# A change to a kernel

A Trainium2 kernel in Tile. Each change is traced through the code before it is run; then its result is given, and at the end why.

## The inputs

From the reference program:

~~~python
D_MODEL = 1024
BATCH = 1
SEQ = 256
DEPTH = 1
CHUNK = 64
Q_BLOCK = 128
D_A = D_MODEL // 2
N_A = 64
H_A = D_A // N_A
LORA_W = max(32, int(round(1.8 * D_A ** 0.5 / 32)) * 32)
LORA_A = max(32, int(round(1.8 * D_A ** 0.5 / 32)) * 32)
LORA_G = max(32, int(round(0.6 * D_A ** 0.8 / 32)) * 32)
LNX_EPS = 64e-5
D_B = D_MODEL // 2
HD_B = 64
H_B = D_B // HD_B
D_FF = ((8 * D_MODEL // 3 + 255) // 256) * 256
RMS_EPS = 1e-6
SHIFT_COLS = 3 * D_A + LORA_W + LORA_A + LORA_G
FOX_COLS = 3 * D_B + H_B
IN_COLS = SHIFT_COLS + FOX_COLS + 2 * D_MODEL
GRID_W = 64
CTX_LEN = 256
RET_HEADS = 4
RET_DK = 256
RET_DV = 512
RET_CHUNK = 128
FOURIER_GROUPS = 4
FOURIER_DG = 256
D_FF_2 = 2816
ROPE_BASE = 10000.0
EPS = 1e-6
N_MOD = 9
RET_QK = RET_HEADS * RET_DK
RET_V = RET_HEADS * RET_DV
FOURIER_W = FOURIER_GROUPS * FOURIER_DG
IN_COLS_2 = 2 * RET_QK + 2 * RET_V + FOURIER_W + 2 * D_MODEL
_drawn_inputs = setup_inputs
def setup_inputs(seed=0):
    out = dict(first_inputs(seed))
    for name, value in second_inputs(seed + 1).items():
        if name != "x":
            out[name + "_2"] = value
    return out
def setup_inputs(seed=0):
    import zlib
    import numpy as np
    out = dict(_drawn_inputs(seed))
    spreads = {}
    factors = {'rwkv_w_up': 8.0,
     'rwkv_a0': 5.093,
     'rwkv_k_k': 4.852,
     'rwkv_k_a': 3.773,
     'rwkv_lnx_g': 4.125,
     'rwkv_lnx_b': 8.0,
     'fox_q_norm': 7.586,
     'fox_k_norm': 8.0,
     'ffn2_norm': 2.987,
     'c_ctx_2': 3.62,
     'b_ada_2': 3.15,
     'norm_ffn1_2': 8.0,
     'norm_mix_2': 8.0,
     'ret_gn_w_2': 25.451,
     'norm_ffn2_2': 30.2,
     'norm_final_2': 8.094}
    for name, (base, spread) in spreads.items():
        noise = np.random.default_rng([zlib.crc32(name.encode()), seed]).standard_normal(out[name].shape)
        drawn = base * np.exp(spread * noise) if base else spread * noise
        out[name] = __import__('jax').numpy.asarray(drawn.astype(out[name].dtype))
    for name, factor in factors.items():
        out[name] = (out[name] * factor).astype(out[name].dtype)
    return out
~~~

## The kernel

This version passes the check below. Parts that the changes do not touch are left out, as marked.

~~~python
import math
from contextlib import ExitStack
from functools import partial
from itertools import chain
import numpy as np
import concourse.bass as bass
import concourse.tile as tile
from concourse import mybir
F32 = mybir.dt.float32
F32R = mybir.dt.float32r
U32 = mybir.dt.uint32
AF = mybir.ActivationFunctionType
ALU = mybir.AluOpType
AX = mybir.AxisListType
P = 128
S = 256
D = 1024
DFF = 2816
EPS = 1e-6
LNX_EPS = 64e-5
H_A, N_A = 8, 64
DECAY_C = math.exp(-0.5)
NEG = -1.0e30
WB = 4
FM = 0
W1, W2, W3 = 0, 0, 0
LV = 0b1010101
FOX = 1
GR = 2
MB = 5
F1 = 0.75
F2 = 0.25
ROWS = {}
# ... lines 34 to 39 left out
NROWS = _r
CONST = {}
# ... lines 42 to 46 left out
NCONST = _c
def _consts():
    t = np.zeros((P, NCONST), np.float64)
    def put(name, a, p0=0):
        c, k = CONST[name]
        assert a.shape[1] == k, (name, a.shape)
        t[p0:p0 + a.shape[0], c:c + k] = a
# ... lines 54 to 70 left out
        c, _ = CONST["diff"]
        t[:, c + n * S:c + (n + 1) * S] = ii - jj
    row = np.repeat(np.arange(4, dtype=np.float32), 64)
    col = np.tile(np.arange(64, dtype=np.float32), 4)
# ... lines 75 to 80 left out
def _dft():
    j = np.arange(256)
    th = 2 * np.pi * ((j[:, None] * j[None, :]) % 256) / 256
    return np.concatenate([np.cos(th), np.sin(th), np.cos(th), -np.sin(th)], 1).astype(np.float32) / np.float32(16)
# ... lines 85 to 98 left out
def prep(inp):
    g = {k: np.ascontiguousarray(np.asarray(v)) for k, v in inp.items()}
    def sq(n):
        return g[n][0] if g[n].ndim == 3 else g[n]
    rows = np.zeros((NROWS, P), np.float32)
    def put(name, v, w=P):
        r, k = ROWS[name]
        v = np.asarray(v).reshape(k, -1)
        rows[r:r + k, :v.shape[1]] = v
# ... lines 108 to 123 left out
    put("qn", np.tile(g["fox_q_norm"][0], 2))
    put("kn", np.tile(g["fox_k_norm"][0], 2))
# ... lines 126 to 135 left out
    out = {
        "x": g["x"][0], "ctx": g["ctx_2"][0], "rows": rows, "cst": _consts(), "dft": _dft(), "msk": _masks(),
        "lora": lora.reshape(P, 1536), "fbias": g["fox_f_bias"], "decays": np.concatenate([g["decay_fwd_2"], g["decay_bwd_2"]], 1),
        "lnx_g": g["rwkv_lnx_g"], "lnx_b": g["rwkv_lnx_b"], "final_norm": g["final_norm"][None], "norm_final": g["norm_final_2"][None],
        "gn_w": g["ret_gn_w_2"], "b_ada": g["b_ada_2"], "w_ada": sq("w_ada_2"),
        "f1w1": sq("ffn1_w1"), "f1w3": sq("ffn1_w3"), "f1w2": sq("ffn1_w2"),
        "f2w1": sq("ffn2_w1"), "f2w3": sq("ffn2_w3"), "f2w2": sq("ffn2_w2"),
        "w_in": win, "rproj": sq("rwkv_proj"), "fproj": sq("fox_proj"), "w_out": sq("w_out"),
        "g1w13": sq("w13_ffn1_2"), "g1w2": sq("w2_ffn1_2"), "g2w13": sq("w13_ffn2_2"), "g2w2": sq("w2_ffn2_2"),
        "qk2": qk, "win2": win2[:, 2048:], "pret": sq("p_ret_2"), "pfour": sq("p_four_2"), "w_out2": sq("w_out_2"),
    }
    return {k: np.ascontiguousarray(v) for k, v in out.items()}
def unit(gen):
    for y in gen:
        if y:
            return
class Kernel:
    def __init__(self, es, tc, A):
        self.tc, self.nc, self.A, self.es = tc, tc.nc, A, es
        pool = lambda **kw: es.enter_context(tc.tile_pool(**kw))
        self.pers = pool(name="pers", bufs=1)
        self.wp = pool(name="wp", bufs=1)
        self.xp = pool(name="xp", bufs=1)
        self.sp = pool(name="sp", bufs=2)
        self.mm = pool(name="mm", bufs=MB, space=bass.MemoryType.PSUM)
        self.sm = pool(name="sm", bufs=8 - MB, space=bass.MemoryType.PSUM)
        self.filler = None
        self.midway = False
        self.micro = []
        self.credit = 0.0
    def scope(self, name, side=None, bufs=1):
        return self.tc.tile_pool(name=name, bufs=bufs, side=side)
    def acc(self):
        return self.mm.tile([P, 512], F32, tag="mm", name="acc")
    def ps(self):
        return self.sm.tile([P, 512], F32, tag="sm", name="ps")
    def dump(self, name, ap):
        if "dbg_" + name in self.A:
            self.nc.sync.dma_start(out=self.A["dbg_" + name], in_=ap)
    def copy(self, out, in_, scale=1.0):
        self.nc.scalar.activation(out, in_, AF.Copy, scale=scale)
    def step(self):
        if self.filler is None:
            return 1
        try:
            y = next(self.filler)
        except StopIteration:
            self.filler = None
            y = 1
        self.midway = y == 0
        return y
    def fill(self, n):
        while n > 0 and self.filler is not None:
            n -= self.step()
    def fill_mm(self, n=1):
        for _ in range(n):
            self.step()
    def settle(self):
        while self.midway:
            self.step()
    def run(self, gen, rate=0.0, other=None):
        for y in gen:
            if y == 0 and self.micro:
                self.micro.pop(0)()
            self.credit += rate * y
            while self.credit >= 1.0:
                self.credit -= 1.0
                if other is None:
                    self.fill(1)
                else:
                    unit(other)
    def split(self, hi, lo, src):
        self.copy(hi, src)
        self.nc.vector.tensor_sub(lo, src, hi.bitcast(F32))
    def wraw(self, src, k0, nk, c0, n):
        raw = self.wp.tile([P, 2048], F32, tag="raw", name="raw", bufs=3)
        rv = raw[:, :nk * n].rearrange("p (k c) -> p k c", k=nk)
        self.nc.sync.dma_start(out=rv, in_=src[k0 * P:(k0 + nk) * P, c0:c0 + n].rearrange("(k p) c -> p k c", p=P))
        return rv
    def weights(self, src, k0, nk, c0, n, per):
        raw = self.wraw(src, k0, nk, c0, n).rearrange("p k c -> p (k c)")
        for h in range(0, nk, per):
            m = min(per, nk - h)
            hi = self.wp.tile([P, 1024], F32R, tag="whi", name="whi", bufs=WB)
            lo = self.wp.tile([P, 1024], F32R, tag="wlo", name="wlo", bufs=WB)
            self.split(hi[:, :m * n], lo[:, :m * n], raw[:, h * n:(h + m) * n])
            yield [(k0 + h + i, hi[:, i * n:(i + 1) * n], lo[:, i * n:(i + 1) * n]) for i in range(m)]
    @staticmethod
    def plan(nk, n):
        per = max(1, 1024 // n)
        if n > 256:
            per = min(per, 2)
        return min(nk, 2 * per), min(nk, per)
    def mm3(self, acc, xh, xl, wh, wl, start, stop):
        mm = self.nc.tensor.matmul
        mm(acc, lhsT=xh, rhs=wh, start=start, stop=False)
        yield 0
        mm(acc, lhsT=xh, rhs=wl, start=False, stop=False)
        yield 0
        mm(acc, lhsT=xl, rhs=wh, start=False, stop=stop)
        yield 0
    def lin(self, accs, X, kx, src, wk0, nk, c0, n, tail=0):
        u, per = self.plan(nk, n)
        held = []
        def mms(part, toks):
            for k, wh, wl in part:
                i = k - wk0
                for t in toks:
                    c = slice(t * P, (t + 1) * P)
                    yield from self.mm3(accs[t][:, :n], X[0][:, kx + i, c], X[1][:, kx + i, c], wh, wl, i == 0, i == nk - 1)
        halves = math.ceil(nk / per)
        done = 0
        for k0 in range(0, nk, u):
            for part in self.weights(src, wk0 + k0, min(u, nk - k0), c0, n, per):
                done += 1
                if done > halves - tail:
                    held.append(part)
                    for _ in mms(part, (0,)):
                        pass
                else:
                    yield from mms(part, (0, 1))
            if not held:
                yield 1
        if held:
            for part in held:
                for _ in mms(part, (1,)):
                    pass
            yield 1
    def linT(self, outs, X, src, c0, n, nk=8, widths=None):
        u, per = self.plan(nk, n)
        mm = self.nc.tensor.matmul
        for k0 in range(0, nk, u):
            for part in self.weights(src, k0, min(u, nk - k0), c0, n, per):
                for f, o in enumerate(outs):
                    w = widths[f] if widths else P
                    f0 = sum(widths[:f]) if widths else f * P
                    first = f % 2 == 0 or widths is not None
                    last = f % 2 == 1 or f == len(outs) - 1 or widths is not None
                    for k, wh, wl in part:
                        a, b = wh[:, f0:f0 + w], wl[:, f0:f0 + w]
                        mm(o[:w], lhsT=a, rhs=X[0][:, k, :], start=k == 0 and first, stop=False)
                        yield 0
                        mm(o[:w], lhsT=a, rhs=X[1][:, k, :], start=False, stop=False)
                        yield 0
                        mm(o[:w], lhsT=b, rhs=X[0][:, k, :], start=False, stop=k == nk - 1 and last)
                        yield 0
            yield 1
    def tsplit(self, src, nb, hi, lo, wcol=None, bcol=None):
        nc = self.nc
        ps = self.ps()
        for i in range(nb):
            nc.tensor.transpose(ps[:, i * P:(i + 1) * P], src[:, i * P:(i + 1) * P], self.ident)
        pv = ps[:, :nb * P].rearrange("p (b t) -> p b t", b=nb)
        if wcol is not None:
            raw = self.sp.tile([P, 4, P], F32, tag="sa", name="nraw", bufs=3)
            nc.vector.tensor_mul(raw[:, :nb], pv, wcol[:, :, None].to_broadcast([P, nb, P]))
            if bcol is not None:
                nc.vector.tensor_add(raw[:, :nb], raw[:, :nb], bcol[:, :, None].to_broadcast([P, nb, P]))
            pv = raw[:, :nb]
        self.split(hi, lo, pv)
    def rstd(self, ss, eps, n=1):
        e = self.sp.tile([P, 16], F32, tag="rs_e", name="rs_e", bufs=4)
        r = self.sp.tile([P, 16], F32, tag="rs_r", name="rs_r", bufs=4)
        self.nc.gpsimd.tensor_scalar_add(e[:, :n], ss, eps)
        self.nc.gpsimd.tensor_tensor(r[:, :n], e[:, :n], self.nhalf[:, :n], ALU.pow)
        return r[:, :n]
    def rms(self, xt):
        ss = self.sp.tile([P, 1], F32, tag="ss", name="ss", bufs=4)
        xs = self.sp.tile([P, D], F32, tag="xs", name="xs", bufs=2)
        self.nc.scalar.activation(xs, xt, AF.Square, scale=1.0 / 32.0, accum_out=ss)
        return xs, self.rstd(ss, EPS)
    def norm_T(self, xt, X, t, wcol, bcol=None):
        xs, r = self.rms(xt)
        self.nc.vector.tensor_scalar_mul(xs, xt, r)
        for b in range(2):
            c = slice(4 * b, 4 * b + 4)
            self.tsplit(xs[:, b * 512:(b + 1) * 512], 4, X[0][:, c, t * P:(t + 1) * P], X[1][:, c, t * P:(t + 1) * P],
                        wcol[:, c], None if bcol is None else bcol[:, c])
    def xT(self):
        return (self.xp.tile([P, 8, S], F32R, tag="xh", name="xh", bufs=2), self.xp.tile([P, 8, S], F32R, tag="xl", name="xl", bufs=2))
    def ffn(self, hp, X, w1, w3, o3, w2, update, acc, sp):
        nc = self.nc
        k0 = 0
        for cols in ((512, 512), (512, 512), (512, 256)):
            nkt = sum(cols) // P
            hh = hp.tile([P, 8, S], F32R, tag="hh", name="hh")
            hl = hp.tile([P, 8, S], F32R, tag="hl", name="hl")
            kt = 0
            for n in cols:
                c0 = (k0 + kt) * P
                a = [acc(), acc()]
                yield from self.lin(a, X, 0, w1, 0, 8, c0, n)
                sa = []
                for t in range(2):
                    s = sp.tile([P, 512], F32, tag="sa", name="sa", bufs=3 if sp is self.sp else 2)
                    nc.scalar.activation(s[:, :n], a[t][:, :n], AF.Silu)
                    sa.append(s)
                b = [acc(), acc()]
                yield from self.lin(b, X, 0, w3, 0, 8, o3 + c0, n)
                for t in range(2):
                    nc.vector.tensor_mul(sa[t][:, :n], sa[t][:, :n], b[t][:, :n])
                    self.tsplit(sa[t], n // P, hh[:, kt:kt + n // P, t * P:(t + 1) * P], hl[:, kt:kt + n // P, t * P:(t + 1) * P])
                kt += n // P
            update(0, 0, None)
            for j in range(2):
                y = [acc(), acc()]
                yield from self.lin(y, (hh, hl), 0, w2, k0, nkt, j * 512, 512, tail=WB if j and k0 + nkt == DFF // P else 0)
                for t in range(2):
                    update(t, j, y[t])
            k0 += nkt
    def upd_half(self, xt):
        def f(t, j, y):
            if y is None:
                return
            c = xt[:, t, j * 512:(j + 1) * 512]
            self.nc.vector.scalar_tensor_tensor(c, y, 0.5, c, ALU.mult, ALU.add)
        return f
    def upd_gate(self, xt, gate):
        G = []
        def f(t, j, y):
            if y is None:
                if not G:
                    G.append(gate())
                return
            c = xt[:, t, j * 512:(j + 1) * 512]
            m = self.sp.tile([P, 512], F32, tag="sa", name="gy", bufs=3)
            self.nc.vector.tensor_mul(m, y, G[-1][:, j * 512:(j + 1) * 512])
            self.nc.vector.tensor_add(c, c, m)
        return f
    def setup(self):
        nc, A, pers = self.nc, self.A, self.pers
        self.x = pers.tile([P, 2, D], F32, name="x_sb")
        ncp = CONST["diff"][0]
        self.cst = pers.tile([P, ncp], F32, name="cst")
        self.ident = self.C("ident")
        rows = self.sp.tile([P, P], F32, tag="rows", name="rows", bufs=2)
        nc.sync.dma_start(out=self.x[:, 0], in_=A["x"][0:P])
        nc.sync.dma_start(out=rows[:NROWS], in_=A["rows"])
        nc.sync.dma_start(out=self.ident, in_=A["cst"][:, :P])
        nc.sync.dma_start(out=self.x[:, 1], in_=A["x"][P:2 * P])
        self.nhalf = pers.tile([P, 16], F32, name="nhalf")
        nc.gpsimd.memset(self.nhalf, -0.5)
        self.cols = pers.tile([P, NROWS], F32, name="cols")
        ps = self.ps()
        nc.tensor.transpose(ps[:, :NROWS], rows[:NROWS], self.ident[:NROWS, :NROWS])
        nc.vector.tensor_copy(self.cols, ps[:, :NROWS])
        self.mods = pers.tile([P, 2, 72], F32, name="mods")
    def setup_rest(self):
        nc, A, pers = self.nc, self.A, self.pers
        rows2 = self.sp.tile([P, P], F32, tag="rows", name="rows2", bufs=2)
        ncp = CONST["diff"][0]
        nc.gpsimd.dma_start(out=rows2[:72], in_=A["b_ada"].rearrange("a (r c) -> (a r) c", c=P))
        nc.gpsimd.dma_start(out=self.cst[:, P:], in_=A["cst"][:, P:ncp])
        self.bada = pers.tile([P, 72], F32, name="bada")
        ps = self.ps()
        nc.tensor.transpose(ps[:, :72], rows2[:72], self.ident[:72, :72])
        nc.vector.tensor_copy(self.bada, ps[:, :72])
        self.cs = pers.tile([P, 2, 8], F32, name="cs")
        r = ROWS["c"][0]
        nc.scalar.activation(self.cs, self.cols[:, r:r + 16].rearrange("p (w k) -> p w k", w=2), AF.Silu)
        self.fb = pers.tile([P, 8], F32, name="fb")
        nc.gpsimd.dma_start(out=self.fb, in_=A["fbias"].to_broadcast([P, 8]))
        yield 1
    def C(self, name):
        c, k = CONST[name]
        return self.cst[:, c:c + k]
    def R(self, name):
        r, k = ROWS[name]
        return self.cols[:, r:r + k]
    def ada(self, ap, chunks):
        nc = self.nc
        late = []
        for j in chunks:
            both = j < 10
            accs = [ap.tile([P, 512], F32, tag="ada%d" % w, name="ada%d" % w, bufs=3) for w in range(1 + both)]
            for u in range(2):
                raw = self.wraw(self.A["w_ada"], 4 * u, 4, j * 512, 512)
                for i in range(4):
                    for w, acc in enumerate(accs):
                        c = self.cs[:, w, 4 * u + i:4 * u + i + 1]
                        if u == 0 and i == 0:
                            (nc.scalar.mul if w else nc.vector.tensor_scalar_mul)(acc, raw[:, i], c)
                        elif w == 0:
                            nc.vector.scalar_tensor_tensor(acc, raw[:, i], c, acc, ALU.mult, ALU.add)
                        else:
                            t = ap.tile([P, 512], F32, tag="adat", name="adat", bufs=2)
                            nc.scalar.mul(t, raw[:, i], c)
                            nc.gpsimd.tensor_add(acc, acc, t)
                if u == 0:
                    yield 1
            self.micro.extend(late)
            late = self.ada_sums(j, accs)
            yield 1
        self.micro.extend(late)
    def ada_sums(self, j, accs):
        nc, n = self.nc, len(accs)
        ps = []
        def sum_of(w, b):
            if not ps:
                ps.append(self.ps())
            nc.tensor.matmul(ps[0][:, w * 4 + b:w * 4 + b + 1], lhsT=accs[w][:, b * P:(b + 1) * P], rhs=self.C("ones")[:, 0:1], start=True, stop=True)
        def finish():
            nc.vector.tensor_add(self.mods[:, 0:n, 4 * j:4 * j + 4], ps[0][:, :4 * n].rearrange("p (w b) -> p w b", w=n),
                                 self.bada[:, None, 4 * j:4 * j + 4].to_broadcast([P, n, 4]))
        return [partial(sum_of, w, b) for w in range(n) for b in range(4)] + [finish]
    def modcols(self, norm, i, w):
        sc = self.mods[:, w, (3 * i + 1) * 8:(3 * i + 2) * 8]
        sh = self.mods[:, w, 3 * i * 8:(3 * i + 1) * 8]
        ws = self.sp.tile([P, 8], F32, tag="ws", name="ws", bufs=4)
        self.nc.vector.scalar_tensor_tensor(ws, sc, 1.0, self.R(norm), ALU.add, ALU.mult)
        return ws, sh
    def gate(self, i, w, scale):
        nc = self.nc
        G = self.sp.tile([P, D], F32, tag="G", name="G", bufs=1)
        for h in range(2):
            ps = self.ps()
            for b in range(4):
                dg = self.sp.tile([P, P], F32, tag="dg", name="dg", bufs=2)
                k = (3 * i + 2) * 8 + 4 * h + b
                nc.vector.tensor_scalar_mul(dg, self.ident, self.mods[:, w, k:k + 1])
                nc.tensor.matmul(ps[:, b * P:(b + 1) * P], lhsT=self.C("ones"), rhs=dg, start=True, stop=True)
            self.copy(G[:, h * 512:(h + 1) * 512], ps, scale=scale)
        return G
    def context_ffn(self, cp):
        nc, A = self.nc, self.A
        for t in range(2):
            nc.gpsimd.dma_start(out=self.ctx[:, t], in_=A["ctx"][t * P:(t + 1) * P])
        X = self.xT()
        while self.micro:
            self.micro.pop(0)()
        m = self.modcols("n_ffn1_2", 0, 1)
        for t in range(2):
            self.norm_T(self.ctx[:, t], X, t, *m)
        yield 1
        yield from self.ffn(cp, X, A["g1w13"], A["g1w13"], DFF, A["g1w2"], self.upd_gate(self.ctx, lambda: self.gate(0, 1, 0.5)), self.acc, cp)
    def context_kv(self, keep):
        nc, A = self.nc, self.A
        X = self.xT()
        m = self.modcols("n_mix_2", 1, 1)
        for t in range(2):
            self.norm_T(self.ctx[:, t], X, t, *m)
        yield 1
        for h in range(4):
            a = self.acc()
            yield from self.linT([a[:, :S], a[:, S:]], X, A["qk2"], h * 512 + S, S)
            self.copy(keep["kc"][:, 2 * h:2 * h + 2, :].rearrange("p a b -> p (a b)"), a)
        for h in range(4):
            a = [self.acc(), self.acc()]
            yield from self.lin(a, X, 0, A["win2"], 0, 8, h * 512, 512)
            for t in range(2):
                self.split(keep["vh"][:, t, h * 512:(h + 1) * 512], keep["vl"][:, t, h * 512:(h + 1) * 512], a[t])
    def fox(self, fp, X, OT):
        nc = self.nc
        pf = fp.tile([P, 2, 1544], F32, name="pf")
        for j in range(4):
            a = [self.acc(), self.acc()]
            yield from self.lin(a, X, 0, self.A["w_in"], 0, 8, 1696 + j * 386, 386)
            for t in range(2):
                self.copy(pf[:, t, j * 386:(j + 1) * 386], a[t][:, :386])
        z = fp.tile([P, 2, 8], F32, name="fz")
        na = fp.tile([P, 2, 8], F32, name="fna")
        nc.vector.tensor_add(z, pf[:, :, 1536:1544], self.fb[:, None, :].to_broadcast([P, 2, 8]))
        nc.vector.scalar_tensor_tensor(na, z, -1.0, z, ALU.mult, ALU.min)
        nc.scalar.activation(na, na, AF.Exp)
        nc.scalar.activation(na, na, AF.Ln, bias=1.0)
        nc.vector.tensor_scalar_min(z, z, 0.0)
        nc.vector.tensor_sub(z, z, na)
        tri, ones, tri_ones = self.C("tri"), self.C("ones"), self.cst[:, CONST["tri"][0]:CONST["tri"][0] + 256]
        ct = fp.tile([P, 2, 8], F32, name="ct")
        cT = fp.tile([8, S], F32, name="cT")
        ps = self.ps()
        nc.tensor.matmul(ps[:, 0:8], lhsT=tri, rhs=z[:, 0], start=True, stop=True)
        nc.tensor.matmul(ps[:, 8:16], lhsT=tri, rhs=z[:, 1], start=True, stop=False)
        nc.tensor.matmul(ps[:, 8:16], lhsT=ones, rhs=z[:, 0], start=False, stop=True)
        nc.vector.tensor_copy(ct.rearrange("p t h -> p (t h)"), ps[:, :16])
        ps = self.ps()
        nc.tensor.matmul(ps[:8, :S], lhsT=z[:, 0], rhs=tri_ones, start=True, stop=False)
        nc.tensor.matmul(ps[:8, P:S], lhsT=z[:, 1], rhs=tri, start=False, stop=True)
        self.copy(cT, ps[:8, :S], scale=-1.0)
        qk = fp.tile([P, 1], F32, name="qk")
        nc.vector.scalar_tensor_tensor(qk, self.R("qn"), 0.125, self.R("kn"), ALU.mult, ALU.mult)
        qT = fp.tile([P, 4, S], F32, name="qT")
        kT = fp.tile([P, 4, S], F32, name="kT")
        for t in range(2):
            sq = self.sp.tile([P, D], F32, tag="xs", name="fsq", bufs=2)
            nc.scalar.activation(sq, pf[:, t, :D], AF.Square, scale=0.125)
            ss = self.sp.tile([P, 16], F32, tag="ss", name="fss", bufs=4)
            nc.vector.tensor_reduce(ss, sq.rearrange("p (h d) -> p h d", h=16), AX.X, ALU.add)
            r = self.rstd(ss, EPS, 16)
            pv = pf[:, t, :D].rearrange("p (h d) -> p h d", h=16)
            nc.vector.tensor_mul(pv, pv, r[:, :, None].to_broadcast([P, 16, 64]))
            for o, w in ((kT, None), (qT, qk)):
                c0 = 512 if w is None else 0
                ps = self.ps()
                for b in range(4):
                    nc.tensor.transpose(ps[:, b * P:(b + 1) * P], pf[:, t, c0 + b * P:c0 + (b + 1) * P], self.ident)
                dst, src = o[:, :, t * P:(t + 1) * P], ps.rearrange("p (b t) -> p b t", b=4)
                if w is None:
# ... lines 534 to 536 left out
        o = fp.tile([P, 2, 512], F32, name="fo")
        fm = self.C("fmask")
        for h in range(8):
# ... lines 540 to 542 left out
            selh = self.ident[:8, h:h + 1].to_broadcast([8, P])
            for i, (c0, n) in enumerate(((0, P), (P, S))):
                nc.tensor.matmul(ps[:, c0:c0 + n], lhsT=q[:, i * P:(i + 1) * P], rhs=k[:, :n], start=True, stop=False)
                nc.tensor.matmul(ps[:, c0:c0 + n], lhsT=selh, rhs=cT[:, :n], start=False, stop=True)
            pr = fp.tile([P, 384], F32, tag="fpr", name="fpr", bufs=2)
            st = fp.tile([P, 4], F32, tag="fst", name="fst", bufs=2)
            for i, (c0, n) in enumerate(((0, P), (P, S))):
                c = slice(c0, c0 + n)
                nc.vector.scalar_tensor_tensor(pr[:, c], ps[:, c], ct[:, i, h:h + 1], fm[:, c], ALU.add, ALU.add)
                nc.vector.tensor_reduce(st[:, i:i + 1], pr[:, c], AX.X, ALU.max, negate=True)
# ... lines 553 to 557 left out
            pT = fp.tile([P, 384], F32, tag="fpT", name="fpT", bufs=2)
# ... lines 559 to 567 left out
        for t in range(2):
            self.tsplit(o[:, t], 4, OT[0][:, :, t * P:(t + 1) * P], OT[1][:, :, t * P:(t + 1) * P])
        yield 1
    def rwkv_lora(self, mp, X):
        nc, A = self.nc, self.A
        lora = mp.tile([P, 3, 512], F32, name="lora")
        nc.gpsimd.dma_start(out=lora, in_=A["lora"].rearrange("p (a b) -> p a b", a=3))
        a = [self.acc()[:, :S], self.acc()[:, :S]]
        yield from self.linT(a, X, A["w_in"], 1536, 160, widths=[64, 96])
        twa = mp.tile([65, S], F32, name="twa")
        sg = mp.tile([96, S], F32, name="sg")
        nc.gpsimd.memset(twa[64:65], 1.0)
        omu = mp.tile([P, 14], F32, name="omu")
# ... lines 581 to 587 left out
    def shift(self, o, u, mu):
        nc = self.nc
        nc.gpsimd.memset(o[:, 0:1], 0.0)
        nc.scalar.activation(o[:, 1:S], u[:, 0:S - 1], AF.Identity, scale=mu[0])
        nc.vector.scalar_tensor_tensor(o, u, mu[1], o, ALU.mult, ALU.add)
    def rwkv(self, rp, X, lora, twa, omu, V, Y, bon):
        nc, A = self.nc, self.A
        mm = nc.tensor.matmul
        msk = rp.tile([P, 1280], mybir.dt.uint8, name="msk")
        for c in range(0, 1280, 640):
            raw = self.sp.tile([P, D], F32, tag="xs", name="mraw", bufs=2)
            nc.gpsimd.dma_start(out=raw[:, :640], in_=A["msk"][:, c:c + 640])
            nc.gpsimd.tensor_copy(msk[:, c:c + 640], raw[:, :640])
        G = rp.tile([P, 4, 2, S], F32, name="G")
        L = rp.tile([P, 4, P], F32, name="L")
        Xi = rp.tile([P, 4, P], F32, name="Xi")
        Yi = rp.tile([P, 4, P], F32, name="Yi")
        Pm = rp.tile([P, 4, P], F32, name="Pm")
        Sb = rp.tile([P, P], F32, name="Sb")
# ... lines 607 to 609 left out
        for p in range(4):
            a, av = self.acc(), self.acc()
            u = [a[:, :S], a[:, S:], av[:, :S]]
            self.settle()
            yield from self.linT(u, X, A["w_in"], p * 384, 384)
            pr, pk, pv = (rp.tile([P, S], F32, name=n) for n in ("pr", "pk", "pv"))
            for i, o in enumerate((pr, pk, pv)):
                self.shift(o, u[i], [m[:, 4 * i + p:4 * i + p + 1] for m in (self.R("mu_rkv"), omu)])
            col = lambda n: self.R(n)[:, p:p + 1]
            sgm = rp.tile([P, 2, P], F32, name="sgm")
            ag = rp.tile([P, S], F32, name="ag")
# ... lines 621 to 627 left out
            kk = rp.tile([P, S], F32, name="kk")
            sq = rp.tile([P, S], F32, name="sq")
# ... lines 630 to 634 left out
            ss = self.sp.tile([P, 4], F32, tag="ss", name="kss", bufs=4)
            nc.vector.tensor_scalar_max(ss, ps[:, :4], 1e-24)
            rn = self.sp.tile([P, 4], F32, tag="rs_r", name="krn", bufs=4)
# ... lines 638 to 647 left out
            E = rp.tile([P, 2, 130], F32, name="E")
            En = rp.tile([P, 2, P], F32, name="En")
            nc.scalar.activation(E, cum[:, :, :130], AF.Exp)
            nc.scalar.activation(En, cum[:, :, 1:129], AF.Exp, scale=-1.0)
            sc = rp.tile([P, 1], F32, name="sc")
            nc.vector.tensor_mul(sc, E[:, 0, 128:129], E[:, 1, 129:130])
            c2 = lambda ap: ap.rearrange("p (c t) -> p c t", c=2)
            AR = rp.tile([P, 2, 2, P], F32, name="AR")
            BK = rp.tile([P, 2, S], F32, name="BK")
# ... lines 657 to 671 left out
            BT = rp.tile([P, 2, P], F32, name="BT")
# ... lines 673 to 675 left out
            for e in range(2):
                r = slice(e * 64, (e + 1) * 64)
                ps = self.ps()
                for c in range(2):
                    mm(ps[:, c * P:(c + 1) * P], lhsT=AR[r, c, 0], rhs=BK[r, 0, c * P:(c + 1) * P], start=True, stop=True)
                nc.vector.copy_predicated(L.rearrange("p (c e) t -> p c e t", e=2)[:, :, e], msk[:, None, 2 * P:3 * P].to_broadcast([P, 2, P]), ps[:, :S].rearrange("p (c t) -> p c t", c=2))
            for m in range(4):
                c, e = divmod(m, 2)
                r = slice(e * 64, (e + 1) * 64)
                ps = self.ps()
                for i in range(2):
# ... lines 687 to 692 left out
            for lv in range(7):
                m = 1 << lv
                right = lambda t: t.rearrange("p a (b w m) -> p a b w m", w=2, m=m)[:, :, :, 1, :]
                left = lambda t: t.rearrange("p a (b w m) -> p a b w m", w=2, m=m)[:, :, :, 0, :]
                blk = lambda t: t.rearrange("p (a b m) -> p a b m", a=4, m=m)
                o = 384 + lv * 128
                my, mx = (msk[:, o + 64 * i:o + 64 * (i + 1)].rearrange("p (b m) -> p b m", m=m)[:, None].to_broadcast([P, 4, 64 // m, m]) for i in range(2))
# ... lines 700 to 723 left out
            for c in range(2):
                Z = rp.tile([P, P], F32, name="Z")
                U = rp.tile([P, P], F32, name="U")
                hd = [(e, 2 * c + e, slice(e * 64, (e + 1) * 64), V[:, c, p * P + e * 64:p * P + (e + 1) * 64]) for e in range(2)]
                ps = self.ps()
                if c:
# ... lines 730 to 746 left out
                if c == 0:
# ... lines 748 to 750 left out
                    for e in range(2):
                        r = slice(e * 64, (e + 1) * 64)
                        nc.vector.tensor_scalar_mul(Sb[r, r], ps[r, r], sc[r])
            yield 1
    def rwkv_out(self, fp, lora, sg, V, Y, bon, YT):
        nc, A = self.nc, self.A
        lg = fp.tile([P, 512], F32, name="lg")
        lb = fp.tile([P, 512], F32, name="lb")
        nc.gpsimd.dma_start(out=lg, in_=A["lnx_g"].to_broadcast([P, 512]))
        nc.gpsimd.dma_start(out=lb, in_=A["lnx_b"].to_broadcast([P, 512]))
        for t in range(2):
            y = Y[:, t].rearrange("p (h d) -> p h d", h=8)
            hb = lambda ap: ap[:, :, None].to_broadcast([P, 8, 64])
            s = self.sp.tile([P, 8], F32, tag="ss", name="ys", bufs=4)
            nc.vector.tensor_reduce(s, y, AX.X, ALU.add)
            nc.vector.tensor_scalar_mul(s, s, -1.0 / 64)
            nc.vector.tensor_add(y, y, hb(s))
            sq = self.sp.tile([P, 512], F32, tag="xs", name="ysq", bufs=2)
            nc.scalar.activation(sq, Y[:, t], AF.Square, scale=0.125)
            s2 = self.sp.tile([P, 8], F32, tag="ss", name="ys2", bufs=4)
# ... lines 771 to 780 left out
            nc.vector.tensor_mul(Y[:, t], Y[:, t], ps)
            self.tsplit(Y[:, t], 4, YT[0][:, :, t * P:(t + 1) * P], YT[1][:, :, t * P:(t + 1) * P])
            self.fill(1)
        yield 1
    def mix1_out(self, fp, X, YT, OT):
        nc, A = self.nc, self.A
        M = fp.tile([P, 2, D], F32, name="M")
        self.settle()
        for j in range(2):
            for n, (Z, proj) in enumerate(((OT, "fproj"), (YT, "rproj"))):
                a = [self.acc(), self.acc()]
                yield from self.lin(a, X, 0, A["w_in"], 0, 8, 3240 + (1 - n) * D + j * 512, 512)
                gs = []
                for t in range(2):
                    s = self.sp.tile([P, 512], F32, tag="sa", name="gs", bufs=3)
                    nc.scalar.activation(s, a[t], AF.Sigmoid)
                    gs.append(s)
                a = [self.acc(), self.acc()]
                yield from self.lin(a, Z, 0, A[proj], 0, 4, j * 512, 512)
                for t in range(2):
                    m = M[:, t, j * 512:(j + 1) * 512]
# ... lines 802 to 806 left out
        X = self.xT()
        for t in range(2):
            for j in range(2):
                c = slice(4 * j, 4 * j + 4)
                self.tsplit(M[:, t, j * 512:(j + 1) * 512], 4, X[0][:, c, t * P:(t + 1) * P], X[1][:, c, t * P:(t + 1) * P])
        self.fill(2)
        for j in range(2):
            y = [self.acc(), self.acc()]
            yield from self.lin(y, X, 0, A["w_out"], 0, 8, j * 512, 512, tail=WB * j)
            for t in range(2):
                c = self.x[:, t, j * 512:(j + 1) * 512]
                nc.vector.tensor_add(c, c, y[t])
        yield 1
    def mixer1(self):
        X = self.xT()
# ... lines 822 to 824 left out
        with self.scope("mx") as mp:
            OT = (mp.tile([P, 4, S], F32R, name="oh"), mp.tile([P, 4, S], F32R, name="ol"))
            V = mp.tile([P, 2, 512], F32, name="V")
            Y = mp.tile([P, 2, 512], F32, name="Y")
            bon = mp.tile([P, 2, 8], F32, name="bon")
# ... lines 830 to 834 left out
            with self.scope("mo") as fp:
                YT = (fp.tile([P, 4, S], F32R, name="yh"), fp.tile([P, 4, S], F32R, name="yl"))
# ... lines 837 to 839 left out
    def retention(self, rp, X, keep, r):
        nc, A = self.nc, self.A
        mm = nc.tensor.matmul
        c0, c1 = CONST["diff"][0], CONST["cos"][0]
        diff = rp.tile([P, 512], F32, name="diff")
        nc.gpsimd.dma_start(out=diff, in_=A["cst"][:, c0:c1])
        trig = self.sp.tile([P, D], F32, tag="G", name="trig", bufs=1)
        nc.gpsimd.dma_start(out=trig[:, :768], in_=A["cst"][:, c1:])
        two = lambda ap: ap.rearrange("p (a b) -> p a b", a=2)
        lg = rp.tile([P, 8], F32, name="lg2")
        l2 = rp.tile([P, 8], F32, name="l2")
# ... lines 851 to 856 left out
        ng = rp.tile([P, 8], F32, name="ng")
        lw = rp.tile([P, 8], F32, name="lw")
        nc.vector.tensor_scalar_mul(ng, lg, -1.0)
        nc.vector.tensor_scalar_mul(lw, lg, 256.0)
        def project_out(h, RT):
            for j in range(2):
                y = [self.acc(), self.acc()]
                yield from self.lin(y, RT, 0, A["pret"], 4 * h, 4, j * 512, 512)
                for t in range(2):
                    c = r[:, t, j * 512:(j + 1) * 512]
                    if h == 0:
                        self.copy(c, y[t])
                    else:
                        nc.vector.tensor_add(c, c, y[t])
        pending = None
        for h in range(4):
            dec = self.sp.tile([P, D], F32, tag="xs", name="dec", bufs=2)
            d, e = dec[:, :512], dec[:, 512:]
            f, b, nb = lg[:, h:h + 1], lg[:, 4 + h:5 + h], ng[:, 4 + h:5 + h]
            t = self.sp.tile([P, 512], F32, tag="sa", name="dt", bufs=3)
# ... lines 877 to 883 left out
            t = self.sp.tile([P, 512], F32, tag="sa", name="dt2", bufs=3)
# ... lines 885 to 887 left out
            a = [self.acc(), self.acc()]
            yield from self.linT([a[0][:, :S], a[0][:, S:], a[1][:, :S], a[1][:, S:]], X, A["qk2"], h * 512, 512)
            rot = []
            for i, n in enumerate(("rq", "rk")):
                o = rp.tile([P, 2, S], F32, name=n)
                for j, op in ((0, ALU.subtract), (1, ALU.add)):
                    t = self.sp.tile([P, 512], F32, tag="sa", name="rt", bufs=3)
# ... lines 895 to 899 left out
            a = [self.acc(), self.acc()]
            yield from self.lin(a, X, 0, A["win2"], 0, 8, h * 512, 512)
            vh, vl = rp.tile([P, 2, 512], F32R, name="vh"), rp.tile([P, 2, 512], F32R, name="vl")
            for t in range(2):
                self.split(vh[:, t], vl[:, t], a[t])
            ph, pl = rp.tile([P, 4, S], F32R, name="ph"), rp.tile([P, 4, S], F32R, name="pl")
            kc = keep["kc"][:, 2 * h:2 * h + 2]
            for g, (kk, dc) in enumerate(((rot[1], d), (kc, e))):
# ... lines 908 to 911 left out
                t = self.sp.tile([P, 512], F32, tag="sa", name="pt", bufs=3)
                nc.vector.scalar_tensor_tensor(t, ps, 1.0 / 16, dc, ALU.mult, ALU.mult)
                self.split(ph[:, 2 * g:2 * g + 2], pl[:, 2 * g:2 * g + 2], two(t))
            a = [self.acc(), self.acc()]
            yield from self.lin(a, X, 0, A["win2"], 0, 8, 2048 + h * 512, 512)
            gw = rp.tile([P, 512], F32, name="gw")
            nc.gpsimd.dma_start(out=gw, in_=A["gn_w"][:, h * 512:(h + 1) * 512].to_broadcast([P, 512]))
            RT = (rp.tile([P, 4, S], F32R, name="rh"), rp.tile([P, 4, S], F32R, name="rl"))
            vc = [keep[n][:, :, h * 512:(h + 1) * 512] for n in ("vh", "vl")]
            sgs = []
            for t in range(2):
                sg = rp.tile([P, 512], F32, tag="sg", name="sg", bufs=2)
                nc.scalar.activation(sg, a[t], AF.Silu)
                nc.vector.tensor_mul(sg, sg, gw)
                sgs.append(sg)
            for t in range(2):
                o = self.acc()
                for j in range(4):
                    w = (vh[:, j], vl[:, j]) if j < 2 else (vc[0][:, j - 2], vc[1][:, j - 2])
                    c = slice(t * P, (t + 1) * P)
                    yield from self.mm3(o, ph[:, j, c], pl[:, j, c], *w, j == 0, j == 3)
                st = self.sp.tile([P, 6], F32, tag="bst", name="bst", bufs=2)
                mv = self.sp.tile([P, 2], F32, tag="bmv", name="bmv", bufs=2)
# ... lines 935 to 937 left out
                on = self.sp.tile([P, 512], F32, tag="sa", name="on", bufs=3)
                nc.vector.tensor_scalar(on, o, mv[:, 0:1], rs, ALU.subtract, ALU.mult)
                nc.vector.tensor_mul(on, on, sgs[t])
                self.tsplit(on, 4, RT[0][:, :, t * P:(t + 1) * P], RT[1][:, :, t * P:(t + 1) * P])
            pending = (h, RT)
            yield 1
        a = [self.acc(), self.acc()]
        yield from self.lin(a, X, 0, A["win2"], 0, 8, 4096, 512)
        yield from project_out(*pending)
        return a
    def fourier(self, fp, X, FT, first):
        nc, A = self.nc, self.A
        for q in range(2):
            if q == 0:
                a = first
            else:
                a = [self.acc(), self.acc()]
                yield from self.lin(a, X, 0, A["win2"], 0, 8, 4096 + q * 512, 512)
            fh, fl = fp.tile([P, 2, 512], F32R, name="fh"), fp.tile([P, 2, 512], F32R, name="fl")
            for t in range(2):
                self.split(fh[:, t], fl[:, t], a[t])
            (cs, cn), = [list(self.weights(A["dft"], 0, 2, 0, 512, 2)) + list(self.weights(A["dft"], 0, 2, 512, 512, 2))]
            gh, gl = fp.tile([P, 4, 512], F32R, name="gh"), fp.tile([P, 4, 512], F32R, name="gl")
            for f in range(4):
                acc = self.acc()
                for t, wh, wl in cs:
                    yield from self.mm3(acc, fh[:, t, f * P:(f + 1) * P], fl[:, t, f * P:(f + 1) * P], wh, wl, t == 0, t == 1)
                self.split(gh[:, f], gl[:, f], acc)
            for g in range(2):
                acc = self.acc()
                for d in range(2):
                    for part in range(2):
                        for k, wh, wl in cn:
                            o = acc[:, d * S:(d + 1) * S]
                            w = slice(part * S + d * P, part * S + (d + 1) * P)
                            m = slice(part * S, (part + 1) * S)
                            yield from self.mm3(o, wh[:, w], wl[:, w], gh[:, 2 * g + k, m], gl[:, 2 * g + k, m], part == 0 and k == 0, part == 1 and k == 1)
                b = 4 * q + 2 * g
                self.split(FT[0][:, b:b + 2], FT[1][:, b:b + 2], acc.rearrange("p (d t) -> p d t", d=2))
            yield 1
    def mix2_out(self, fp, X, FT, r):
        nc, A = self.nc, self.A
        for j in range(2):
            gs = {}
            for n, c0 in ((0, 5120), (1, 6144)):
                a = [self.acc(), self.acc()]
                yield from self.lin(a, X, 0, A["win2"], 0, 8, c0 + j * 512, 512)
                for t in range(2):
                    s = fp.tile([P, 512], F32, tag="sg", name="gs", bufs=2)
# ... lines 987 to 991 left out
            a = [self.acc(), self.acc()]
            yield from self.lin(a, FT, 0, A["pfour"], 0, 8, j * 512, 512)
            for t in range(2):
                c = r[:, t, j * 512:(j + 1) * 512]
                nc.vector.tensor_mul(gs[t], gs[t], a[t])
                nc.vector.tensor_add(c, c, gs[t])
        X = self.xT()
        for t in range(2):
            for j in range(2):
                c = slice(4 * j, 4 * j + 4)
                self.tsplit(r[:, t, j * 512:(j + 1) * 512], 4, X[0][:, c, t * P:(t + 1) * P], X[1][:, c, t * P:(t + 1) * P])
        yield 1
        upd = self.upd_gate(self.x, lambda: self.gate(1, 0, 1.0))
        upd(0, 0, None)
        for j in range(2):
            y = [self.acc(), self.acc()]
            yield from self.lin(y, X, 0, A["w_out2"], 0, 8, j * 512, 512, tail=WB * j)
            for t in range(2):
                upd(t, j, y[t])
        yield 1
    def mixer2(self, keep, kscope):
        X = self.xT()
# ... lines 1014 to 1017 left out
        with self.scope("mr") as mp:
            r = mp.tile([P, 2, D], F32, name="r")
# ... lines 1020 to 1022 left out
            with self.scope("ft") as fp:
                FT = (fp.tile([P, 8, S], F32R, name="fth"), fp.tile([P, 8, S], F32R, name="ftl"))
                yield from self.fourier(fp, X, FT, first)
                yield from self.mix2_out(fp, X, FT, r)
    def final(self, norm, out=None):
        nc = self.nc
        w = self.sp.tile([P, D], F32, tag="G", name="fn", bufs=1)
        nc.gpsimd.dma_start(out=w, in_=self.A[norm].to_broadcast([P, D]))
        for t in range(2):
            xt = self.x[:, t]
            xs, rs = self.rms(xt)
            nc.vector.scalar_tensor_tensor(xt if out is None else xs, xt, rs, w, ALU.mult, ALU.mult)
            if out is not None:
                nc.sync.dma_start(out=out[t * P:(t + 1) * P], in_=xs)
    def block_ffn(self, norm, w1, w3, o3, w2, mod=None, pre=0):
        X = self.xT()
        m = (self.R(norm),) if mod is None else self.modcols(norm, mod, 0)
        for t in range(2):
            self.norm_T(self.x[:, t], X, t, *m)
        self.fill(pre)
        upd = self.upd_half(self.x) if mod is None else self.upd_gate(self.x, lambda: self.gate(mod, 0, 0.5))
        A = self.A
        with self.scope("ffn") as fp:
            yield from self.ffn(fp, X, A[w1], A[w3], o3, A[w2], upd, self.acc, self.sp)
    def whole(self, out):
        self.setup()
        right = ExitStack()
        cx = right.enter_context(self.scope("cx", side="right"))
        self.ctx = cx.tile([P, 2, D], F32, name="ctx_sb")
# ... lines 1052 to 1062 left out
        keep = dict(kc=self.ctx.rearrange("p a (b c) -> p (a b) c", c=S), vh=kp.tile([P, 2, 2048], F32R, name="vch"), vl=kp.tile([P, 2, 2048], F32R, name="vcl"))
# ... lines 1064 to 1071 left out
        for _ in ad:
# ... lines 1073 to 1082 left out
OUT = "out_0_dram"
def kernel(**inputs):
    import concourse.bacc as bacc
    from concourse.bass_utils import run_bass_kernel_spmd
    arrays = {"in_" + k + "_dram": v for k, v in prep(inputs).items()}
    nc = bacc.Bacc("TRN2", target_bir_lowering=False, num_devices=1)
    A = {k[3:-5]: nc.dram_tensor(k, v.shape, mybir.dt.from_np(v.dtype), kind="ExternalInput").ap() for k, v in arrays.items()}
    out = nc.dram_tensor(OUT, (S, D), F32, kind="ExternalOutput").ap()
    with tile.TileContext(nc) as tc:
        with ExitStack() as es:
            Kernel(es, tc, A).whole(out)
    r = run_bass_kernel_spmd(nc, [arrays], core_ids=[0])
    return r.results[0][OUT].reshape(1, S, D)
~~~

## The check

Each version is built for the chip and then run in the instruction-level simulator with its race detector on. The run must end, and the outputs must be finite and agree with the reference within bounds. A version can fail by a data race, a semaphore race, a deadlock, NaN or inf, wrong values, a read of memory that it has not written, or a refusal by the build. The simulator fills memory that was never written with NaN and refuses most reads of bytes that still belong to an earlier tile. Tile gives a tile its slot at its first write; tiles of one tag take their slots in the order in which the code first writes them, while other ready work may be reordered; a deadlock over slots is found when the kernel is built.

## Change 1, to the kernel above

~~~diff
--- before.py
+++ after.py
@@ -323,18 +323,21 @@
             kt = 0
             for n in cols:
                 c0 = (k0 + kt) * P
-                a = [acc(), acc()]
-                yield from self.lin(a, X, 0, w1, 0, 8, c0, n)
+                banks = n // 512 + (n % 512 > 0)
+                a = [acc() for _ in range(banks)]
+                halves = lambda a: [o[:, i * S:(i + 1) * S] for o in a for i in range(2)]
+                yield from self.linT(halves(a), X, w1, c0, n)
                 sa = []
-                for t in range(2):
+                for i in range(banks):
                     s = sp.tile([P, 512], F32, tag="sa", name="sa", bufs=3 if sp is self.sp else 2)
-                    nc.scalar.activation(s[:, :n], a[t][:, :n], AF.Silu)
+                    nc.scalar.activation(s, a[i], AF.Silu)
                     sa.append(s)
-                b = [acc(), acc()]
-                yield from self.lin(b, X, 0, w3, 0, 8, o3 + c0, n)
-                for t in range(2):
-                    nc.vector.tensor_mul(sa[t][:, :n], sa[t][:, :n], b[t][:, :n])
-                    self.tsplit(sa[t], n // P, hh[:, kt:kt + n // P, t * P:(t + 1) * P], hl[:, kt:kt + n // P, t * P:(t + 1) * P])
+                b = [acc() for _ in range(banks)]
+                yield from self.linT(halves(b), X, w3, o3 + c0, n)
+                for i in range(banks):
+                    nc.vector.tensor_mul(sa[i], sa[i], b[i])
+                    c = slice(kt + 2 * i, kt + 2 * i + 2)
+                    self.split(hh[:, c], hl[:, c], sa[i].rearrange("p (f t) -> p f t", f=2))
                 kt += n // P
             update(0, 0, None)
             for j in range(2):
~~~

### Trace

1. The diff has one hunk, inside the `for n in cols` loop of `ffn`.
   - `a = [acc(), acc()]` becomes `banks` tiles of the PSUM tag "mm", with `banks = n // 512 + (n % 512 > 0)`.
   - The new lambda `halves` cuts each bank into two [128, 256] views.
   - `lin` becomes `linT` for `w1`, and again for `w3` at `o3 + c0`.
   - The SiLU and the multiply now loop over banks, on full 512-wide tiles of tag "sa".
   - The `tsplit` transpose through tag "sm" goes away. A direct `split` now writes `hh`/`hl` blocks `kt + 2*i` to `kt + 2*i + 2`.

2. Operands of `linT`. For `n = 512`, `plan(8, 512)` gives `per = min(2, 2) = 2` and `u = 4`. `weights` therefore yields parts of two k-tiles, each [128, 512] inside a 1024-wide `whi`/`wlo`. Each matmul takes `a = wh[:, f0:f0 + w]` or `b = wl[:, f0:f0 + w]`, [128, 128], as stationary operand and `X[0][:, k, :]` or `X[1][:, k, :]`, [128, 256], as moving operand. Its output is `o[:128]`, [128, 256] fp32, half of a 2 KiB bank. Both operands are F32R tiles in SBUF, and the output is fp32 in PSUM. The shapes are legal.

3. Do the two halves of a bank disturb each other's accumulation? `first = f % 2 == 0` gives `start=True` only to `f = 0` at `k = 0`. In the first part (k = 0, 1) all matmuls of `f = 0` come before any of `f = 1`. The Trainium skill's PSUM page says a first-flagged matmul clears the written bits of the whole bank on its quadrants, and that a second group with disjoint columns then overwrites where the bits are clear. The `f = 1` group at columns 256 to 511 relies on exactly that, and no later start occurs in the bank. TensorE matmuls complete in program order, so this accumulation is sound.

4. Orientation. `lhsT.T @ rhs` puts features on partitions and tokens on columns. Bank column `f*256 + t` thus holds feature block f, token t. `sa[i].rearrange("p (f t) -> p f t", f=2)` has shape [128, 2, 256], and so does `hh[:, c]` for a two-block slice. This matches the layout that the later `lin(y, (hh, hl), ...)` expects, so dropping the transpose is consistent for the blocks that are produced.

5. How many feature blocks are produced? Transposed, n features by 256 tokens take `n/128` blocks of 256 columns, which is `n/256` banks.
   - `n = 512`: `banks = 1 + 0 = 1`, and `halves(a)` has 2 views. The loop `for f, o in enumerate(outs)` takes f = 0 and 1, with `f0 = 0` and `128`. Weight columns 0 to 255 are used; columns 256 to 511 are loaded and split but never multiplied.
   - `n = 256`: `banks = 0 + 1 = 1`, with 2 views over columns 0 to 255. That count is complete.

   So each 512-wide step computes two of its four blocks. Both `w1` and `w3` use the same `banks`, so the multiply is consistent but covers only those two.

6. Are the other blocks written elsewhere? Consider the first group, `cols = (512, 512)`, `nkt = 8`.
   - First n: `kt = 0`, `i = 0`, `c = slice(0, 2)`, so `split` writes `hh[:, 0:2]` and `hl[:, 0:2]`. Then `kt += n // P` makes kt 4.
   - Second n: `c = slice(4, 6)`, and blocks 4 and 5 are written. kt becomes 8.
   - Blocks 2, 3, 6 and 7 receive nothing. `hh` and `hl` are fresh tiles of tags "hh" and "hl" in each group, and these two `split` outputs are their only writers in `ffn`.
   - The last group, `cols = (512, 256)`, writes 0 and 1, then 4 and 5, while `nkt = 6`; blocks 2 and 3 stay unwritten there too.

7. Who reads the missing blocks? `yield from self.lin(y, (hh, hl), 0, w2, k0, nkt, j * 512, 512, ...)` runs over k-tiles `i = 0..7`. Its `mms` uses `X[0][:, kx + i, c]` and `X[1][:, kx + i, c]` as stationary operands. With `per = 2`, the first part reads blocks 0 and 1, which are written. The second part begins at `i = 2` and reads `hh[:, 2, 0:128]`, which no instruction wrote in this tile. This happens in the first group of whichever `ffn` instance runs first, for j = 0, on every schedule. The address either was never filled, and holds NaN, or still belongs to an earlier tile, which the simulator refuses.

8. Could the missing blocks be harmless? Their weights are real rows of `w2`, since `w2` is read from row `k0 * P` on, and all are accumulated into `y`. Nothing masks them. If the read itself were let through as NaN, `update` would add it to `self.x` or `self.ctx`; the bad read comes before that.

9. Slots and space. "mm" has `MB = 5` banks, and a step now allocates one for `a` and one for `b`, fewer than the former two each. "sa" needs one tile per step where two were live before, with bufs 3 or 2. The "sm" tiles from `tsplit` in this loop are gone. No waiting cycle arises from these, and SBUF does not grow. `linT` yields 0s and 1s as `lin` does, so `run` and `settle` keep working. The bodies of `whole` and the mixers are partly left out, but the finding does not depend on them.

10. Engines and order. `nc.scalar.activation(s, a[i], AF.Silu)` reads a bank whose 512 columns were all written by the two views. `nc.vector.tensor_mul(sa[i], sa[i], b[i])` has a single PSUM input. `split` reads SBUF on ScalarE and VectorE, and Tile orders these by tile accesses. No race comes out of it.

11. Weighing. The certain fault, met on every schedule, is the second projection reading `hh` blocks 2 and 3 that `banks` left unwritten. NaN in the outputs would be only its consequence, and wrong values a later one still. The forecast is a failure by reading memory that was never written or that still holds another tile's data.

Verdict before the run: it reads memory that it has not written, or goes out of bounds (chance of passing: 2 in 100).

### Result

The version read memory that it had not written, or went out of bounds.

~~~text
RuntimeError: Attempt to read data for sbuf tensor hh_154 (id: 27) accessed memory that's uninitialized
~~~

## Trying a fix

Steps 5 to 7 found this fault: the uninitialized read of `hh_154` is the `w2` projection reaching feature blocks 2 and 3, skipped because `banks` is 1 for `n = 512`. A repair must supply `n // 256` banks; the views, SiLU, multiply and split then follow that one count.

~~~diff
--- before.py
+++ after.py
@@ -324,5 +324,5 @@
             for n in cols:
                 c0 = (k0 + kt) * P
-                banks = n // 512 + (n % 512 > 0)
+                banks = n // S
                 a = [acc() for _ in range(banks)]
                 halves = lambda a: [o[:, i * S:(i + 1) * S] for o in a for i in range(2)]
~~~

For 512 columns there are two banks and four views, so blocks `kt` to `kt + 3` are written; for 256, one bank covers both blocks. The three groups fill 8, 8 and 6 blocks, exactly `nkt`. Each bank gets one start. Live `acc` and `sa` tiles return to at most two per projection, as in the passing kernel. The remaining risk is a slot cycle with the interleaved filler, whose driver is partly left out; it looks small. Chance of passing: 91 in 100.

The patched version passed the check.

The run confirms that `n // S` banks close the read and that outputs agree within bounds; the patched version was not run on a chip. The patch cures the fault: four blocks are now computed and written per 512-wide step. It adds no ordering and keeps the transposed layout without `tsplit`. It gives up the lower count of one bank per operand at `n = 512`. No other printed place needs mending.

## Why change 1 failed

The check itself gives the rule: a version can fail by a read of memory that it has not written, here the `w2` matmuls' read of `hh`. So the blocks written must match the step `kt += n // P`. Before the change, each accumulator held all `n` features for one token tile, and `tsplit` wrote `n // P` blocks for both token tiles, so the two agreed for either width.

A chip would be harmed too: by the code, half of each 512-wide step is never computed, and whatever lies in those bytes is multiplied by real rows of `w2` (not run).

The trace in hindsight. The forecast was right, and steps 5 to 7 decided it; they hold.

In step 9, the saving of banks is right for the failing code, where `banks` is 1 for both widths. In the patched version it remains only for `n = 256`, while `n = 512` takes two banks for `a` and two for `b`, as before the change.

The result settles step 7's alternative: the bytes counted as uninitialized, not as another tile's. Step 3's shared-bank accumulation is used by the patched version as well, in each of its banks.

To carry over. When a projection is changed to produce its output transposed, recount the PSUM banks from feature blocks times tokens, and check that the blocks written match the step by which the destination index advances.
